# A change to a kernel

A Trainium2 kernel in Tile. Each change is traced through the code before it is run; then its result is given, and at the end why.

## The inputs

From the reference program:

~~~python
D_MODEL = 1024
BATCH = 1
SEQ = 512
DEPTH = 1
N_META = 16
EPS = 1e-6
D_FF = 2816
MLA_HEADS = 8
MLA_Q_RANK = 256
MLA_KV_RANK = 128
MLA_NOPE = 64
MLA_ROPE = 32
MLA_V = 64
ROPE_THETA = 10000.0
Q_BLOCK = 128
GDN_HEADS = 8
GDN_DK = 64
GDN_DV = 64
CONV_K = 4
CHUNK = 64
SPLITS = (MLA_Q_RANK, MLA_KV_RANK, MLA_ROPE,
          GDN_HEADS * GDN_DK, GDN_HEADS * GDN_DK, GDN_HEADS * GDN_DV,
          GDN_HEADS, GDN_HEADS, GDN_HEADS * GDN_DV,
          D_MODEL, D_MODEL)
D_IN = sum(SPLITS)
GDN_CONV_CH = 2 * GDN_HEADS * GDN_DK + GDN_HEADS * GDN_DV
HEAD_DIM = 64
D_MIX = D_MODEL
A_HEADS = D_MIX // 2 // HEAD_DIM
A_KV = A_HEADS // 4
B_HEADS = D_MIX // 2 // HEAD_DIM
B_KV = B_HEADS // 4
D_A = A_HEADS * HEAD_DIM
D_B = B_HEADS * HEAD_DIM
KV_A = A_KV * HEAD_DIM
KV_B = B_KV * HEAD_DIM
N_HEADS_TOTAL = A_HEADS + B_HEADS
SWA_WINDOW = 128
ATTN_BLOCK = 128
CMP_LEN = 32
CMP_STRIDE = 16
CMP_HIDDEN = 256
SEL_LEN = 64
SEL_TOPK = 16
NSA_WINDOW = 512
NSA_Q_CHUNK = 32
def setup_inputs(seed=0):
    out = dict(first_inputs(seed))
    for name, value in second_inputs(seed + 1).items():
        if name != "x":
            out[name + "_2"] = value
    return out
def setup_inputs(seed=0):
    import zlib
    import numpy as np
    out = dict(_drawn_inputs(seed))
    spreads = {}
    factors = {'ffn1_norm': 5.821,
     'mix_norm': 4.563,
     'q_norm': 8.0,
     'kv_norm': 8.0,
     'gdn_norm': 7.908,
     'ffn2_norm': 7.483,
     'final_norm': 2.902,
     'b_ada_2': 8.0,
     'norm_gain_2': 5.818,
     'b_nsa_gate_2': 8.0,
     'q_gain_a_2': 8.0,
     'k_gain_a_2': 8.0,
     'sinks_2': 49.783,
     'q_gain_b_2': 8.0,
     'k_gain_cmp_2': 8.0,
     'k_gain_sel_2': 8.0,
     'k_gain_win_2': 8.0,
     'cmp_pos_k_2': 8.0,
     'cmp_pos_v_2': 3.282,
     'w_cmp_k1_2': 5.766,
     'w_cmp_k2_2': 5.322,
     'rel_bias_2': 4.322}
    for name, (base, spread) in spreads.items():
        noise = np.random.default_rng([zlib.crc32(name.encode()), seed]).standard_normal(out[name].shape)
        drawn = base * np.exp(spread * noise) if base else spread * noise
        out[name] = __import__('jax').numpy.asarray(drawn.astype(out[name].dtype))
    for name, factor in factors.items():
        out[name] = (out[name] * factor).astype(out[name].dtype)
    return out
~~~

## The kernel

This version passes the check below. Parts that the changes do not touch are left out, as marked.

~~~python
import math
from contextlib import ExitStack
from itertools import chain
import numpy as np
import concourse.bass as bass
import concourse.tile as tile
from concourse import mybir
F32 = mybir.dt.float32
F32R = mybir.dt.float32r
U8 = mybir.dt.uint8
AF = mybir.ActivationFunctionType
ALU = mybir.AluOpType
# ... lines 13 to 15 left out
NM = 16
S = 512
NT = S + NM
D = 1024
KD = 8
FF = 2816
KF = FF // 128
HF = KF // 2
EPS = 1e-6
BIG = 1e30
# ... lines 26 to 28 left out
FULL = [(0, 512)]
# ... lines 30 to 36 left out
def _vec(v):
    return np.ascontiguousarray(v.reshape(-1, 128).T)
class Pack:
    def __init__(self):
        self.parts, self.at, self.n = [], {}, 0
    def add(self, name, a):
        a = np.asarray(a, np.float32).reshape(128, -1)
        self.at[name] = (self.n, a.shape[1])
        self.parts.append(a)
        self.n += a.shape[1]
# ... lines 47 to 53 left out
def shape_constants():
# ... lines 55 to 77 left out
    cmp_ = np.zeros((128, 4, 32), np.float32)
# ... lines 79 to 105 left out
def prep(inp):
# ... lines 107 to 120 left out
    for n in WIN_ORDER:
        key = n.rstrip("0123456789")
        j = int(n[len(key):] or 0)
        blocks.append(seg[key][:, 128 * j:128 * j + 128].reshape(KD, 128, 128).transpose(1, 0, 2))
    a["win"] = np.ascontiguousarray(np.stack(blocks))
    wq = f("w_uq")[0].reshape(256, 8, 96)
    wq = np.concatenate([wq, wq[:, :, 80:], wq[:, :, 64:80]], 2).reshape(2, 128, 1024)
    wk = f("w_ukv")[0].reshape(128, 8, 128)
    a["wml"] = np.ascontiguousarray(np.stack([np.concatenate([wq[0, :, 256 * p:256 * p + 256], wq[1, :, 256 * p:256 * p + 256],
                                                              wk[:, 2 * p, :64], wk[:, 2 * p + 1, :64]], 1) for p in range(4)]))
    a["wmv"] = np.ascontiguousarray(wk[:, :, 64:].reshape(128, 512))
# ... lines 132 to 138 stand in the diff
    seg = {n: w[:, o[i]:o[i + 1]] for i, n in enumerate(names)}
    a["w2t"] = np.ascontiguousarray(np.concatenate([seg[n] for n in ["qa", "ka", "va", "ks", "vs", "qb", "kw", "vw", "gb"]], 1)
# ... lines 141 to 148 stand in the diff
    for n in ("ffn1_norm", "mix_norm", "q_norm", "kv_norm", "ffn2_norm"):
        v.add(n, _vec(f(n)[0]))
    v.add("final_norm", _vec(f("final_norm")))
# ... lines 152 to 158 stand in the diff
        v.add(n, np.concatenate([f(n)[0], f(n)[0]]))
    for n in "kv":
        v.add("pos" + n, f(f"cmp_pos_{n}_2")[0].reshape(16, 2, 64).transpose(1, 2, 0))
    a["vec"] = v.get()
    packs, masks = shape_constants()
    cat = {}
    for i, c in enumerate(packs):
# ... lines 166 to 169 left out
def weave(main, side=(), rate=1.0, fill=(), fill_rate=0.0):
    side, due, fdue = iter(side), 0.0, 0.0
    for _ in main:
        due, fdue = due + rate, fdue + fill_rate
        while due >= 1:
            next(side, None)
            due -= 1
        while fdue >= 1:
            next(fill, None)
            fdue -= 1
    for _ in side:
        fdue += fill_rate
        while fdue >= 1:
            next(fill, None)
            fdue -= 1
def body(tc, A, out, VAT, CAT, tap=lambda name, ap: None):
    nc = tc.nc
    V, SC, G, T, SY = nc.vector, nc.scalar, nc.gpsimd, nc.tensor, nc.sync
    es = ExitStack()
    def pool(name, bufs=1, side="left", st=es, **k):
        return st.enter_context(tc.tile_pool(name=name, bufs=bufs, side=side, **k))
    def scope():
        st = ExitStack()
        es.callback(st.close)
        return st
# ... lines 195 to 197 left out
    wp = pool("weights")
    big = pool("big")
    sm = pool("small", 3)
# ... lines 201 to 205 left out
    C = lambda n: col(cst, CAT, n)
    W = lambda n, j=None: col(vec, VAT, n, j)
    ident, ones = C("ident"), C("ones")
# ... lines 209 to 211 left out
    SY.dma_start(out=vec, in_=A["vec"])
    turn = {}
    ALL = "01234567"
    def bank(group=ALL):
        i = turn.get(group, 0)
        turn[group] = i + 1
        b = group[i % len(group)]
        return psum.tile([128, 512], F32, tag="b" + b, name="b" + b)
    feed, fed = [], []
    HW = 640
    def split_weights(src, shape):
        n = int(np.prod(shape[1:]))
        raw = wp.tile([128, 1024], F32, tag="wraw", name="wraw", bufs=RAWS)
        def view(t, dims):
            t = t[:, :int(np.prod(dims))]
            return t.rearrange("p (a b) -> p a b", a=dims[0]) if len(dims) == 2 else t
        SY.dma_start(out=view(raw, shape[1:]), in_=src)
        pieces = [(0, shape[1:])]
        if len(shape) == 3 and shape[1] > 1:
            h = (shape[1] + 1) // 2
# ... lines 232 to 242 stand in the diff
                opened.append(split_weights(*feed.pop(0)))
            piece = next(opened[0], None)
            if piece is None:
                opened.pop()
                continue
            hi, lo, raw, w, views = piece
            SC.activation(hi[:, :w], raw, AF.Copy)
# ... lines 250 to 256 stand in the diff
            n = min(step, K - o)
            feed.append((src[:, o:o + n], (128, n, 128)))
    def split_x(hi, lo, src, scale=None):
        if scale is None:
            SC.activation(hi, src, AF.Copy)
            V.tensor_sub(lo, src, hi.bitcast(F32))
        else:
            SC.activation(hi, src, AF.Copy, scale=scale)
            V.scalar_tensor_tensor(lo, src, scale, hi.bitcast(F32), op0=ALU.mult, op1=ALU.subtract)
    def mm3(ps, wh, wl, xh, xl, start, stop):
        T.matmul(ps, lhsT=wh, rhs=xh, start=start, stop=False)
        T.matmul(ps, lhsT=wh, rhs=xl, start=False, stop=False)
        T.matmul(ps, lhsT=wl, rhs=xh, start=False, stop=stop)
    def parts(hi, lo, cols):
        return [(hi[:, :, o:o + w], lo[:, :, o:o + w]) for o, w in cols]
    def mm_steps(banks, K, xs):
        one = len(banks) > 1 and banks[0].tensor is banks[1].tensor
        k = 0
        while k < K:
            wh, wl = next_w()
# ... lines 277 to 286 left out
    def mm_block(*args):
        for _ in mm_steps(*args):
            pass
    def rpow(dst, src):
        G.tensor_tensor(out=dst, in0=src, in1=C("mhalf")[0:src.shape[0], 0:src.shape[1]], op=ALU.pow)
    def token_rsqrt(acc, blocks, nfeat, name, grp=ALL):
# ... lines 293 to 304 left out
    def rows(dst, r, meta, grp=ALL):
        dg = sm.tile([128, 4, 128], F32, tag="diag", name="diag", bufs=1)
        V.tensor_tensor(out=dg, in0=ident.unsqueeze(1).to_broadcast([128, 4, 128]),
                        in1=r[:, 0:4].unsqueeze(2).to_broadcast([128, 4, 128]), op=ALU.mult)
        p = bank(grp)
        T.matmul(p, lhsT=ones, rhs=dg.rearrange("p a b -> p (a b)"), start=True, stop=True)
        o = NM if meta else 0
        SC.activation(dst[:, o:o + S], p, AF.Copy)
        if meta:
            d2 = sm.tile([NM, NM], F32, tag="diag2", name="diag2", bufs=1)
            V.tensor_scalar(d2, ident[:NM, :NM], r[:NM, 4:5], None, op0=ALU.mult)
            p2 = bank(grp)
            T.matmul(p2[:, :NM], lhsT=ones[:NM, :], rhs=d2, start=True, stop=True)
            SC.activation(dst[:, 0:NM], p2[:, :NM], AF.Copy)
    def add_square(acc, src, first, tp):
        if first:
            SC.activation(acc, src, AF.Square)
        else:
# ... lines 323 to 340 stand in the diff
            gh = gp.tile([128, HF, n_tok], F32R, name="gh")
            gl = gp.tile([128, HF, n_tok], F32R, name="gl")
            turn[ALL] = 0
            for hf in range(2):
                late = None
                for m in range(HF):
                    pg = [bank() for _ in halves]
                    mm_block(pg, KD, xs)
                    if late:
                        next(sc, None)
                        late()
                    pu = [bank() for _ in halves]
                    mm_block(pu, KD, xs)
                    def gated(m=m, pg=pg, pu=pu):
                        g = tp.tile([128, n_tok], F32, tag="g", name="g")
                        u = tp.tile([128, n_tok], F32, tag="u", name="u")
                        t = tp.tile([128, n_tok], F32, tag="t", name="t")
                        for b, (o, w) in zip(pg, halves):
                            V.tensor_mul(g[:, o:o + w], b[:, :w], R[:, o:o + w])
                        SC.activation(t, g, AF.Tanh, scale=0.5)
                        for b, (o, w) in zip(pu, halves):
                            V.tensor_mul(u[:, o:o + w], b[:, :w], R[:, o:o + w])
                        V.scalar_tensor_tensor(g, t, 1.0, g, op0=ALU.add, op1=ALU.mult)
                        V.tensor_mul(u, u, g)
                        split_x(gh[:, m], gl[:, m], u)
                    if hf == m == 0:
                        sc, late = scales(), gated
                        next(sc)
                    else:
# ... lines 370 to 383 stand in the diff
    X = [None, None]
    for i in (1, 0):
        xp = pool(f"xg{i}", side="right", st=(xst, xbst)[i])
        X[i] = tuple(xp.tile([128, KD, HALVES[i][1]], F32R, name=f"x{c}{i}") for c in "hl")
# ... lines 388 to 393 stand in the diff
    for k0, n in ((0, 1), (1, 1), (2, 2), (4, 2), (6, 2)):
        SY.dma_start(out=hT[:, k0:k0 + n], in_=A["xT"][:, k0:k0 + n])
        if k0 in (0, 2):
            prefetch(1 + k0 // 2)
        for k in range(k0, k0 + n):
            split_all(k, "ffn1_norm")
    SY.dma_start(out=cst, in_=A["cst0"])
    def scales1():
        for k in range(KD):
            add_square(accq, hT[:, k], k == 0, sm)
# ... lines 404 to 410 stand in the diff
    for m in range(KD):
        split_all(m, "mix_norm")
        SY.dma_start(out=hD[:, m], in_=hT[:, m, NM:])
    tap("h1", hT)
    if tap("stop1", None):
        return es.close()
    hst.close()
    bD = dram.tile([16, 384], F32, name="bD")
    def distances(tp):
        c5 = tp.tile([128, 768], F32, name="c5", bufs=1)
        SY.dma_start(out=c5[:16], in_=A["cst3"][:16, 768:])
        oh = tp.tile([32, 768], F32, name="oh", bufs=1)
        SY.dma_start(out=oh, in_=A["cst3"][:32, 0:768])
        rel = tp.tile([32, 16], F32, name="rel", bufs=1)
        SY.dma_start(out=rel, in_=A["rel"])
# ... lines 426 to 461 left out
    XF = [(X[0][0][:, :, NM:], X[0][1][:, :, NM:]), X[1]]
    HF_ = [(0, 256), (256, 256)]
    def win(name, banks, tp, cin=None, half=None):
# ... lines 465 to 467 left out
        xs = X if every else XF if half is None else [XF[half]]
        if every or half is not None:
            pp = [bank(banks) for _ in xs]
        else:
            p = bank(banks)
            pp = [p[:, o:o + w] for o, w in HF_]
        yield from mm_steps(pp, KD, xs)
        yield True
        def scaled(dst, r=slice(0, 128)):
# ... lines 477 to 488 left out
            t = tp.tile([128, NT], F32, tag="ct", name="ct")
            SC.activation(t, y, AF.Tanh, scale=0.5)
            V.scalar_tensor_tensor(s2[:, i], t, 1.0, y, op0=ALU.add, op1=ALU.mult)
        elif key == "ba":
            scaled(ba, slice(0, 16))
            scaled(krope, slice(64, 128))
# ... lines 495 to 498 left out
        elif key == "z":
            zr = tp.tile([128, S], F32, tag="gr", name="zr")
            scaled(zr)
            t = tp.tile([128, S], F32, tag="gt", name="zt")
            SC.activation(t, zr, AF.Tanh, scale=0.5)
# ... lines 504 to 509 stand in the diff
            SC.activation(gr, gr, AF.Tanh, scale=0.5)
            SY.dma_start(out=thD[:, j + (8 if key == "gg" else 0), o:o + w], in_=gr)
    N_FIRST = 13
    RATE0, RATE1, RATE2, RATE3 = 0.8, 0.7, 1.5, 2.0
    with ExitStack() as st:
        tp = pool("conv_t", 2, side="right", st=st)
        cins = [tp.tile([128, NT + 3], F32, name=f"cin{i}", bufs=1) for i in range(3)]
        for c in cins:
            V.memset(c[:, 0:3], 0.0)
        def mask(lv):
            mf = gtp.tile([128, 2, 128], F32, tag="gt", name="mf")
            SY.dma_start(out=mf, in_=A["msk"][:, lv])
# ... lines 522 to 540 left out
    hb = lambda ap, n=64: ap.unsqueeze(2).to_broadcast([ap.shape[0], ap.shape[1], n])
    v3 = lambda ap, n: ap.rearrange("p (a b) -> p a b", a=n)
    bk = {"side": "4567", "tree": ("2", "3")}
    def latent():
        grp = bk["side"]
        aq = sm.tile([128, NT], F32, tag="sq", name="aq", bufs=2)
        SC.activation(aq[:, :S], cq[:, 0], AF.Square)
        aq2 = sm.tile([128, NT], F32, tag="sq", name="aq2", bufs=2)
# ... lines 549 to 552 left out
        akv = sm.tile([128, NT], F32, tag="sq", name="akv", bufs=2)
# ... lines 554 to 579 left out
    SY.dma_start(out=cg, in_=A["cst1"])
# ... lines 581 to 597 left out
    def rates():
# ... lines 599 to 604 left out
        V.tensor_scalar(beta, beta, 0.5, 0.5, op0=ALU.mult, op1=ALU.add)
        V.tensor_tensor(out=sa, in0=pv[:, :, 8:16], in1=bc4(W("dt_bias"), 5), op=ALU.add)
        yield
        SC.activation(e1, sa, AF.Abs)
        SC.activation(e1, e1, AF.Exp, scale=-1.0)
        V.tensor_scalar(e2, e1, 2.0, None, op0=ALU.add)
# ... lines 611 to 618 left out
        V.tensor_scalar(sa, sa, 0.0, None, op0=ALU.max)
        V.scalar_tensor_tensor(sa, se, 2.0, sa, op0=ALU.mult, op1=ALU.add)
# ... lines 621 to 634 left out
        gl = ge[:, 64:96].rearrange("p (b j r) -> p b j r", b=4, r=2)
# ... lines 636 to 640 left out
        V.tensor_scalar(hbeta, beta, 0.5, None, op0=ALU.mult)
# ... lines 642 to 645 left out
    def tl(nm, bufs=1, meta=False):
# ... lines 647 to 650 left out
    def chunk_inputs(b, d):
# ... lines 652 to 661 left out
        sq = tl("sqt")
# ... lines 663 to 667 left out
        if not meta:
# ... lines 669 to 672 left out
            sq = tl("sqt")
# ... lines 674 to 692 left out
        todo = [("kT", kn, 2), ("nkT", nkb, 1)]
# ... lines 694 to 700 left out
        for nm, src, bufs in todo:
# ... lines 702 to 709 left out
    def tree_inputs(b, d, qs=(0, 1)):
# ... lines 711 to 753 left out
    def tree(b, d):
# ... lines 755 to 759 left out
        for lv in range(1, levels):
            last = lv == levels - 1
# ... lines 762 to 798 left out
    def scan(b, d):
# ... lines 800 to 836 left out
        sq = tl("sqt")
# ... lines 838 to 850 left out
        V.tensor_scalar(ss[:, 0:8], ss[:, 0:8], 1.0 / 64, EPS, op0=ALU.mult, op1=ALU.add)
        rpow(rs[:, 0:8], ss[:, 0:8])
        V.tensor_tensor(out=v3(ot, 8), in0=v3(ot, 8), in1=hb(rs[:, 0:8]), op=ALU.mult)
        yield
        p = bank(bk["side"])
        for j in range(4):
            T.transpose(p[:, j * 128:j * 128 + 128], ot[:, j * 128:j * 128 + 128], ident)
        V.tensor_tensor(out=og[:, :, b * 128:b * 128 + 128], in0=v3(p, 4), in1=zs[:, :, b * 128:b * 128 + 128], op=ALU.mult)
        yield
    D_ = {b: {} for b in (4, 0, 1, 2, 3)}
    side = chain(rates(), chunk_inputs(4, D_[4]), latent(), tree_inputs(4, D_[4]), tree(4, D_[4]), scan(4, D_[4]), chunk_inputs(0, D_[0]))
# ... lines 862 to 867 stand in the diff
        return es.close()
    bk.update(side="456", tree=("01", "23"))
    with ExitStack() as st:
        pools[True] = pool("gdn_b", 1, side="right", st=st)
        fill = gates(1, pools[True], "7")
        weave(tree_inputs(0, D_[0], (0,)), tree_inputs(0, D_[0], (1,)), 1.0, fill, RATE1)
        for b in range(4):
            side = [scan(b - 1, D_[b - 1])] if b else []
            if b < 3:
                side += [chunk_inputs(b + 1, D_[b + 1]), tree_inputs(b + 1, D_[b + 1])]
            weave(tree(b, D_[b]), chain(*side), RATE2, fill, RATE1)
        weave(scan(3, D_[3]), (), 0, fill, RATE3)
        for _ in fill:
# ... lines 881 to 887 left out
    QB, SB, TB, OB = "01", "234", "56", "7"
# ... lines 889 to 893 left out
    SY.dma_start(out=causal, in_=A["cst2"][:, NT:])
# ... lines 895 to 907 left out
    def project(h):
# ... lines 909 to 911 left out
        wh, wl = wm[0]
# ... lines 913 to 927 left out
    def scores(hp, d):
        d["pn"] = []
        for h in (2 * hp, 2 * hp + 1):
# ... lines 931 to 934 left out
            for i in (3, 2, 1, 0):
                nk = NM + 128 * (i + 1)
                parts = [(0, nk)] if nk <= 512 else [(0, 264), (264, 264)]
# ... lines 938 to 945 left out
                last = len(parts) - 1
# ... lines 947 to 953 left out
    def outputs(hp, d):
# ... lines 955 to 958 left out
        for par in range(2):
            pm = bank(TB)
# ... lines 961 to 1011 left out
    def merge_gdn():
# ... lines 1013 to 1017 left out
        for m in range(KD):
            p = bank("01")
            yield from mm_steps([p], 4, [(ogh, ogl)])
            V.scalar_tensor_tensor(yg[:, m], yg[:, m], 1.0, p, op0=ALU.add, op1=ALU.mult)
    weave(merge_gdn(), outputs(3, hd_[3]), 0.8)
    wst.close()
    tap("om", om)
    if tap("stop4", None):
        return es.close()
    x2st, h2st = scope(), scope()
    x2p = pool("xg2", side="right", st=x2st)
    xh = x2p.tile([128, KD, S], F32R, name="xh2")
# ... lines 1030 to 1035 stand in the diff
        mh, ml = tp.tile([128, KD, S], F32R, name="mh"), tp.tile([128, KD, S], F32R, name="ml")
        for j in range(4):
            split_x(omh[:, j], oml[:, j], om[:, j])
        for m in range(KD):
            ta = tp.tile([128, S], F32, tag="ta", name="ta", bufs=2)
            SY.dma_start(out=ta, in_=thD[:, m])
            p = bank()
            mm_block([p], 4, [(omh, oml)])
# ... lines 1044 to 1048 left out
        for m in range(KD):
# ... lines 1050 to 1052 left out
            add_square(accq[:, :S], h2[:, m], m == 0, sm)
            split_x(xh[:, m], xl[:, m], h2[:, m], W("ffn2_norm", m))
    m1st.close()
    gst.close()
    XS = [(128 * i, 128) for i in range(4)]
    def scales2():
        r = token_rsqrt(accq, XS, D, "r3", "6")
        yield
        rows(R, r, False, "7")
    tap("h2", h2)
    if tap("stop5", None):
# ... lines 1064 to 1098 stand in the diff
    tok(1536, 280)
    for i in range(2, 4):
        feed_block(A["w2f"][i], KD)
# ... lines 1102 to 1155 stand in the diff
        yield
        rows(accq, ssv[:, 4:8], False, "7")
        yield
        for m in range(KD):
            V.scalar_tensor_tensor(h2[:, m], h2[:, m], W("final_norm", m), accx, op0=ALU.mult, op1=ALU.mult)
            SY.dma_start(out=xD[:, m], in_=h2[:, m])
            yield
    KAh, KAl, KWh, KWl, KSh, KSl = ([bp.tile([128, n], F32R, name=f"{nm}{g}") for g in range(2)] for nm, n in
                                    (("KAh", S), ("KAl", S), ("KWh", S), ("KWl", S), ("KSh", S + 32), ("KSl", S + 32)))
    VT = {nm: bp.tile([128, 4, 128], F32, name=nm) for nm in ("va", "vs", "vw")}
    qan = bp.tile([128, 4, 512], F32, name="qan")
    qbn = bp.tile([128, 4, 512], F32, name="qbn")
    zz = bp.tile([128, 8, S], F32, name="zz")
    GB = bp.tile([128, 4, 24], F32, name="GB")
    VC = [bp.tile([128, 4, 64], F32, name=f"vc{g}") for g in range(2)]
    for t in VC:
        G.memset(t, 0.0)
    qga = bp.tile([128, 2], F32, name="qga")
    V.tensor_scalar(qga[:, 0:1], W("q_gain_a_2", 0), -0.125, None, op0=ALU.mult)
    V.tensor_scalar(qga[:, 1:2], W("q_gain_b_2", 0), -0.125, None, op0=ALU.mult)
    nsink = bp.tile([128, 8], F32, name="nsink")
    V.tensor_scalar(nsink, W("sinks_2"), -1.0, None, op0=ALU.mult)
# ... lines 1178 to 1188 stand in the diff
                    T.matmul(pp[tb][:, :n], lhsT=xl[:, k, t], rhs=wh[:, 0], start=False, stop=k == 7)
                yield
        def head_norm(ps, n):
            sq = tp.tile([128, 512], F32, tag="hsq", name="hsq")
            r = tp.tile([128, 16], F32, tag="hr", name="hr", bufs=4)
            o = 0
            for p in ps:
                w = p.shape[1]
                SC.activation(sq[:, o:o + w], p, AF.Square)
                o += w
            V.reduce_sum(r[:, 0:n], v3(sq[:, :o], n), axis=AX.X)
            V.tensor_scalar(r[:, 0:n], r[:, 0:n], 1.0 / 64, EPS, op0=ALU.mult, op1=ALU.add)
            rpow(r[:, 8:8 + n], r[:, 0:n])
            return r[:, 8:8 + n]
# ... lines 1203 to 1228 left out
        def post_kw(pp):
            rr = []
            for tb in range(4):
                V.tensor_add(GB[:, tb], pp[tb][:, 256:280], W("b_nsa_gate_2"))
                rr.append(head_norm([pp[tb][:, 0:128]], 2))
                SC.activation(VT["vw"][:, tb], pp[tb][:, 128:256], AF.Copy)
                yield
            SC.activation(GB, GB, AF.Tanh, scale=0.5)
            V.tensor_scalar(GB, GB, 0.5, 0.5, op0=ALU.mult, op1=ALU.add)
            V.tensor_scalar(GB[:, 0, 0:24:3], GB[:, 0, 0:24:3], C("rowok"), None, op0=ALU.mult)
            kw = []
            yield from keys(pp, 0, rr, kw)
            p = bank(TG)
            T.matmul(p[:, 0:96], lhsT=C("flip"), rhs=GB.rearrange("p a b -> p (a b)"), start=True, stop=True)
# ... lines 1243 to 1253 stand in the diff
            yield from mm_steps([p], KD, [(xh, xl)])
            kt = tp.tile([128, S], F32, tag="kt", name="kt")
            SC.activation(kt, p, AF.Copy)
            k2 = tp.tile([128, 2, S], F32, tag="kc2", name="kc2")
            G.memset(k2[64:128, :, S - 1:S], 0.0)
            for g in range(2):
                SY.dma_start(out=k2[0:64, g], in_=kt[64 * g:64 * g + 64])
                SY.dma_start(out=k2[64:128, g, 0:S - 1], in_=kt[64 * g:64 * g + 64, 1:S])
            w2 = tp.tile([128, 2, 64], F32, tag="wc2", name="wc2")
            SY.dma_start(out=w2, in_=A["wc2" + "kv"[i]])
            cmp_.append((k2, w2))
        def flat_c(i):
            fl = tp.tile([128, 16, 2, 32], F32, tag="fl", name="fl", bufs=1)
            G.memset(fl[:, :, :, 31:32], 0.0)
            pos = W("pos" + "kv"[i])
            for g in range(2):
                src = cmp_[i][0][:, g].rearrange("p (n c s) -> p c n s", n=32, c=8, s=2)[:, :, :, 0]
                for u in range(2):
                    V.tensor_tensor(out=fl[:, 8 * u:8 * u + 8, g, 0:31], in0=src[:, :, u:u + 31],
                                    in1=hb(pos[:, 8 * u:8 * u + 8], 31), op=ALU.add)
                yield
            fh = tp.tile([128, 1024], F32R, tag="fh", name="fh")
            fo = tp.tile([128, 1024], F32R, tag="fo", name="fo")
# ... lines 1277 to 1309 stand in the diff
                        V.tensor_copy(VC[g][32 * j:32 * j + 32, j], p[32 * g:32 * g + 32, :64])
                yield
                return
            sq = tp.tile([64, 64], F32, tag="csq", name="csq")
            r = tp.tile([64, 4], F32, tag="cr", name="cr")
            SC.activation(sq, p[:64, :64], AF.Square, accum_out=r[:, 0:1])
            V.tensor_scalar(r[:, 1:2], r[:, 0:1], 1.0 / 64, EPS, op0=ALU.mult, op1=ALU.add)
            rpow(r[:, 2:3], r[:, 1:2])
            yield
            kd = tp.tile([64, 2, 64], F32, tag="kd", name="kd")
            for a in range(2):
                V.tensor_scalar(kd[:, a], p[:64, :64], r[:, 2:3], None, op0=ALU.mult)
            yield
            p = bank(TG)
            T.transpose(p[:, 0:64], kd.rearrange("p a b -> p (a b)"), ident[:64, :64])
            for g in range(2):
                split_x(KSh[g][:, 0:32], KSl[g][:, 0:32], p[:, 32 * g:32 * g + 32], W("k_gain_cmp_2", 0))
            yield
        def gate_z(i, grp):
            p = bank(grp)
            yield from mm_steps([p], KD, [(xh, xl)])
# ... lines 1331 to 1353 stand in the diff
    tap("qan", qan); tap("qbn", qbn); tap("zz", zz); tap("GB", GB)
    tap("ks0", KSh[0].bitcast(F32)); tap("ks1", KSh[1].bitcast(F32)); tap("vc0", VC[0]); tap("vc1", VC[1])
    if tap("stop8", None):
        return es.close()
    yst = scope()
    yp = pool("y", st=yst)
# ... lines 1360 to 1365 left out
    with ExitStack() as st:
        tp = pool("at_t", 1, st=st)
# ... lines 1368 to 1384 left out
            qh = tp.tile([128, S], F32R, tag="qs", name="qh", bufs=4)
            ql = tp.tile([128, S], F32R, tag="qs", name="ql", bufs=4)
            split_x(qh, ql, p, qga[:, 0:1])
            shared[hp] = qh, ql
        def queries_b(hp):
            p = queries(qbn, hp)
            qs = []
            for par in range(2):
                q = tp.tile([128, S], F32R, tag="qs", name="qs", bufs=4)
                hi, lo = rs[par], rs[1 - par]
# ... lines 1395 to 1398 left out
        def scores_a(hp, d):
# ... lines 1400 to 1407 left out
            for par in range(2):
# ... lines 1409 to 1416 left out
                for i in (3, 2, 1, 0):
# ... lines 1418 to 1420 left out
                    qs = slice(i * 128, i * 128 + 128)
                    p = bank(SG)
                    mm3(p[:, c0:256], qh[rs[par], qs], ql[rs[par], qs], KAh[g][rs[par], k0:k1], KAl[g][rs[par], k0:k1], True, True)
                    V.tensor_tensor_reduce(out=pn[:, i, c0:256], in0=p[:, c0:256], in1=ba_[par][:, c0:256], op0=ALU.add, op1=ALU.min,
                                           scale=1.0, scalar=nsink[:, h:h + 1], accum_out=mx[:, i:i + 1])
# ... lines 1426 to 1451 left out
        bias = [tp.tile([128, 512], F32, name=f"bias{i}") for i in range(4)]
# ... lines 1453 to 1455 left out
        def scores_b(hp, br, d):
# ... lines 1457 to 1463 left out
            for par in range(2):
# ... lines 1465 to 1475 left out
                for i in (3, 2, 1, 0):
                    nk = 128 * (i + 1)
                    parts = [(0, off + nk)] if off + nk <= 512 else [(0, 272), (272, 272)]
                    m_ = lambda k: mx[:, k, i:i + 1]
                    for n_, (o, w) in enumerate(parts):
# ... lines 1481 to 1484 left out
                        if skip:
                            V.tensor_tensor_reduce(out=pc[:, i], in0=p[:, :32], in1=cmpm[:, i], op0=ALU.add, op1=ALU.min,
                                                   scale=1.0, scalar=BIG, accum_out=m_(0))
                        a, z = o + skip - off, o + w - off
                        V.tensor_tensor_reduce(out=pn[:, i, a:z], in0=p[:, skip:w], in1=bt[par][:, 512 - nk + a:512 - nk + z],
                                               op0=ALU.add, op1=ALU.min, scale=1.0, scalar=BIG if n_ == 0 else m_(2),
                                               accum_out=m_(2) if n_ < len(parts) - 1 else m_(1))
# ... lines 1492 to 1574 left out
def kernel(**inputs):
# ... lines 1576 to 1579 left out
    feeds, A = {}, {}
    for name, a in arrays.items():
        key = f"in_{name}_dram"
        feeds[key] = np.ascontiguousarray(a)
        A[name] = nc.dram_tensor(key, a.shape, mybir.dt.from_np(a.dtype), kind="ExternalInput").ap()
# ... lines 1585 to 1589 left out
~~~

## The check

Each version is built for the chip and then run in the instruction-level simulator with its race detector on. The run must end, and the outputs must be finite and agree with the reference within bounds. A version can fail by a data race, a semaphore race, a deadlock, NaN or inf, wrong values, a read of memory that it has not written, or a refusal by the build. The simulator fills memory that was never written with NaN and refuses most reads of bytes that still belong to an earlier tile. Tile gives a tile its slot at its first write; tiles of one tag take their slots in the order in which the code first writes them, while other ready work may be reordered; a deadlock over slots is found when the kernel is built. The race detector takes semaphore waits and drains, with what follows from them, as order. Queue order serves between TensorE's matmuls and transposes, except in the row-tile case below; on another engine it does not order a compute instruction's write after an earlier compute instruction's read, whatever the distance. It also counts as data races, when nothing orders them, two engines on one PSUM bank and 32-partition quadrant, reads included; two matmuls from different row tiles of one tiling mode into one bank and quadrant; and two Pool instructions in which different Q7 cores both read or both write the same 16 partitions, the cores being counted from each operand's start partition. A wait on an engine's compute instruction covers its earlier compute instructions. Most reads of SBUF or PSUM bytes last written under another tensor's name are refused, padding included.

## Change 1, to the kernel above

~~~diff
--- before.py
+++ after.py
@@ -132,7 +132,8 @@
     a["wmo"] = _cols(f("w_mla_o")[0], KD)
     a["wgo"] = _cols(f("w_gdn_o")[0], KD)
     a["wo"] = _cols(f("w_out")[0], KD)
-    a["wada"] = np.ascontiguousarray(f("w_ada_2")[0].reshape(KD, 128, 3072))
+    a["wada"] = np.ascontiguousarray(f("w_ada_2")[0].T.reshape(24, 128, D))
+    a["crow"] = np.ascontiguousarray(np.broadcast_to(f("c_2")[0][None], (128, D)))
     w = f("w_in_2")[0]
     o = np.cumsum([0, 512, 128, 128, 512, 512, 128, 128, 128, 128, 128, 128, 512, 24])
     names = ["qa", "ka", "va", "za", "qb", "kc", "vc", "ks", "vs", "kw", "vw", "zb", "gb"]
@@ -141,8 +142,8 @@
                                     .reshape(KD, 128, 512 * 3 + 280))
     a["w2f"] = _cols(np.concatenate([seg[n] for n in ["kc", "vc", "za", "zb"]], 1), 10)
     a["wo2"] = _cols(f("w_out_2")[0], KD)
+    a["wc1"] = np.ascontiguousarray(np.concatenate([f(f"w_cmp_{n}1_2")[0].reshape(16, 128, 256) for n in "kv"], 2).transpose(1, 0, 2))
     for n in "kv":
-        a["wc1" + n] = np.ascontiguousarray(f(f"w_cmp_{n}1_2")[0].reshape(16, 128, 256).transpose(1, 0, 2))
         a["wc2" + n] = np.ascontiguousarray(f(f"w_cmp_{n}2_2")[0].reshape(2, 128, 64).transpose(1, 0, 2))
     a["rel"] = np.ascontiguousarray(f("rel_bias_2"))
     v = Pack()
@@ -152,7 +153,6 @@
     v.add("conv", f("conv_w")[0].T.reshape(12, 128, 4).transpose(1, 0, 2))
     for n in ("a_log", "dt_bias", "sinks_2", "b_nsa_gate_2"):
         v.add(n, np.broadcast_to(f(n)[0][None], (128, f(n).shape[1])))
-    v.add("c", _vec(f("c_2")[0]))
     v.add("bada", _vec(f("b_ada_2")[0]))
     v.add("ng2", _vec(f("norm_gain_2")[0]))
     for n in ("gdn_norm", "q_gain_a_2", "k_gain_a_2", "q_gain_b_2", "k_gain_cmp_2", "k_gain_sel_2", "k_gain_win_2"):
@@ -232,11 +232,16 @@
             pieces = [(0, (h, shape[2])), (h * shape[2], (shape[1] - h, shape[2]))]
         for o, dims in pieces:
             n = int(np.prod(dims))
-            hi = wp.tile([128, HW], F32R, tag="whi", name="whi", bufs=HALF)
-            lo = wp.tile([128, HW], F32R, tag="wlo", name="wlo", bufs=HALF)
+            made[0] += 1
+            more = extra[0] is not None and made[0] % (HALF + 1) == 0
+            hi, lo = [extra[0].tile([128, HW], F32R, tag=t + "x", name=t + "x", bufs=1) if more else
+                      wp.tile([128, HW], F32R, tag=t, name=t, bufs=HALF) for t in ("whi", "wlo")]
             yield hi, lo, raw[:, o:o + n], n, [view(t, dims) for t in (hi, lo)]
     RAWS, HALF, AHEAD = 3, 3, 2
     opened = []
+    extra, made = [None], [0]
+    def close_extra():
+        extra[0] = None
     def prefetch(n):
         while len(fed) < n and (feed or opened):
             if not opened:
@@ -250,7 +255,7 @@
             V.tensor_sub(lo[:, :w], raw, hi[:, :w].bitcast(F32))
             fed.append(views)
     def next_w():
-        prefetch(AHEAD + 1)
+        prefetch(AHEAD + 1 + (extra[0] is not None))
         return fed.pop(0)
     def feed_block(src, K, step=8):
         for o in range(0, K, step):
@@ -323,18 +328,20 @@
             q = tp.tile([128, src.shape[1]], F32, tag="sq", name="sq", bufs=2)
             SC.activation(q, src, AF.Square)
             V.tensor_add(acc, acc, q)
+    N_ENDS = 3
+    ENDS = [(0, 256), (256, 256)]
     def feed_ffn(n):
         for hf in range(2):
             for m in range(HF):
                 for q in range(2):
                     feed_block(A["wgu" + n][hf * HF + m, q], KD, 8 if feed else 4)
-            for m in range(KD):
-                feed_block(A["wdn" + n][m, :, hf * HF:(hf + 1) * HF], HF)
+            for m in list(range(KD)) + (list(range(KD - N_ENDS, KD)) if n == "2" and hf == 1 else []):
+                feed_block(A["wdn" + n][m, :, hf * HF:(hf + 1) * HF], HF, 6)
     feed_ffn("1")
     GATES = [f"g{c}{i}" for c in "mg" for i in range(8)]
     for name in WIN_ORDER + GATES:
         feed_block(A["win"][WIN_ORDER.index(name)], KD)
-    def ffn(h, n_tok, halves, xs, scales, done, step=None):
+    def ffn(h, n_tok, halves, xs, scales, done, step=None, ends=()):
         with ExitStack() as st:
             gp = pool("ffn_g", st=st)
             tp = pool("ffn_t", 2, st=st)
@@ -370,14 +377,17 @@
                         late = gated()
                     if step:
                         step()
-                for m in range(KD):
-                    pd = [bank() for _ in halves]
-                    mm_block(pd, HF, parts(gh, gl, halves))
-                    for b, (o, w) in zip(pd, halves):
+                todo = [(m, halves) for m in range(KD)]
+                if hf == 1 and ends:
+                    todo = todo[:-N_ENDS] + [(m, [e]) for e in ends for m in range(KD - N_ENDS, KD)]
+                for m, cols in todo:
+                    pd = [bank() for _ in cols]
+                    mm_block(pd, HF, parts(gh, gl, cols))
+                    for b, (o, w) in zip(pd, cols):
                         hs = h[:, m, o:o + w]
                         V.scalar_tensor_tensor(hs, b[:, :w], 0.25, hs, op0=ALU.mult, op1=ALU.add)
                     if hf == 1:
-                        done(m, tp)
+                        done(m, tp, cols[0][0], sum(w for _, w in cols))
     R = big.tile([128, NT], F32, name="R")
     accq = big.tile([128, NT], F32, name="accq")
     xbst, xst = scope(), scope()
@@ -388,6 +398,8 @@
     def split_all(k, name):
         for (hi, lo), (o, w) in zip(X, HALVES):
             split_x(hi[:, k], lo[:, k], hT[:, k, o:o + w], W(name, k))
+    wxst = scope()
+    extra[0] = pool("weights_x1", side="right", st=wxst)
     warm = sm.tile([128, 8], F32, tag="tv", name="warm")
     V.memset(warm, 0.0)
     SC.activation(warm, warm, AF.Tanh)
@@ -404,7 +416,7 @@
         r = token_rsqrt(accq, XB + [MB], D, "r1", "6")
         yield
         rows(R, r, True, "7")
-    def next1(m, tp):
+    def next1(m, tp, o, w):
         add_square(accq, hT[:, m], m == 0, tp)
     ffn(hT, NT, HALVES, X, scales1, next1)
     hD = dram.tile([128, KD, S], F32, name="hD")
@@ -504,6 +516,8 @@
             V.scalar_tensor_tensor(zs[:, j], t, 1.0, zr, op0=ALU.add, op1=ALU.mult)
             G.tensor_scalar(zs[:, j], zs[:, j], W("gdn_norm", 0), 0.5, op0=ALU.mult, op1=ALU.mult)
         else:
+            if name == "gg6" and half == 0:
+                close_extra()
             o, w = HF_[half]
             gr = tp.tile([128, w], F32, tag="ga", name="gr", bufs=3)
             V.tensor_mul(gr, pp[0][:, :w], R[:, NM + o:NM + o + w])
@@ -862,6 +876,7 @@
     gates = lambda half, tp, banks: chain(*[win(n, banks, tp, None, half) for n in GATES])
     weave(chain(*[win(n, "01", gtp) for n in WIN_ORDER[N_FIRST:-16]], gates(0, gtp, "01")), side, RATE0)
     ost.close()
+    wxst.close()
     xst.close()
     tap("s2", s2); tap("krope", krope[64:128]); tap("ba", ba); tap("zs", zs)
     if tap("stop2", None):
@@ -1030,6 +1045,7 @@
     xl = x2p.tile([128, KD, S], F32R, name="xl2")
     h2p = pool("h2", side="right", st=h2st)
     h2 = h2p.tile([128, KD, S], F32, name="h2")
+    extra[0] = pool("weights_x2", side="right", st=h2st)
     with ExitStack() as st:
         tp = pool("merge", 1, st=st)
         omh, oml = tp.tile([128, 4, S], F32R, name="omh"), tp.tile([128, 4, S], F32R, name="oml")
@@ -1064,35 +1080,42 @@
         return es.close()
     ast = scope()
     apl = pool("ada", side="right", st=ast)
-    madd = apl.tile([128, 3, 1024], F32, name="madd")
-    csil = apl.tile([128, 8], F32, name="csil")
-    SC.activation(csil, W("c"), AF.Tanh, scale=0.5)
+    mdp = pool("mod")
+    mod = mdp.tile([128, 24], F32, name="mod")
+    csil = apl.tile([128, D], F32, name="csil")
+    ct = apl.tile([128, D], F32, tag="wada", name="ct", bufs=3)
+    SY.dma_start(out=ct, in_=A["crow"])
+    SC.activation(csil, ct, AF.Tanh, scale=0.5)
     V.tensor_scalar(csil, csil, 0.5, 0.5, op0=ALU.mult, op1=ALU.add)
-    V.tensor_mul(csil, csil, W("c"))
-    ada_todo = [(k, q) for k in range(KD) for q in range(3)]
+    V.tensor_mul(csil, csil, ct)
+    ada_todo = list(range(24))
     def ada_step():
         if not ada_todo:
             return
-        k, q = ada_todo.pop(0)
-        raw = apl.tile([128, 1024], F32, tag="wada", name="wada", bufs=2)
-        SY.dma_start(out=raw, in_=A["wada"][k, :, q * 1024:(q + 1) * 1024])
-        if k == 0:
-            V.tensor_scalar(madd[:, q], raw, csil[:, 0:1], None, op0=ALU.mult)
-        else:
-            V.scalar_tensor_tensor(madd[:, q], raw, csil[:, k:k + 1], madd[:, q], op0=ALU.mult, op1=ALU.add)
-    mdp = pool("mod")
+        q = ada_todo.pop(0)
+        raw = apl.tile([128, D], F32, tag="wada", name="wada", bufs=3)
+        SY.dma_start(out=raw, in_=A["wada"][q])
+        V.tensor_tensor_reduce(out=raw, in0=raw, in1=csil, op0=ALU.mult, op1=ALU.add, scale=1.0, scalar=0.0,
+                               accum_out=mod[:, q:q + 1])
     accx = accq[:, :S]
     accf = mdp.tile([128, S], F32, name="accf")
-    def next2(m, tp):
-        add_square(accx, h2[:, m], m == 0, tp)
-        q = tp.tile([128, S], F32, tag="sq", name="sqf", bufs=2)
-        SC.activation(q, h2[:, m], AF.Square, scale=W("final_norm", m))
+    def next2(m, tp, o, w):
+        c = slice(o, o + w)
+        add_square(accx[:, c], h2[:, m, c], m == 0, tp)
+        q = tp.tile([128, S], F32, tag="sq", name="sqf", bufs=2)[:, :w]
+        SC.activation(q, h2[:, m, c], AF.Square, scale=W("final_norm", m))
         if m == 0:
             V.tensor_copy(accf, q)
         else:
-            V.tensor_add(accf, accf, q)
+            V.tensor_add(accf[:, c], accf[:, c], q)
+        if o and m < KD - 1:
+            next(halves2[0])
+        if m == KD - 1 and not o:
+            halves2.append(stats(0))
+            halves2.append(stats(1))
     tok = lambda c0, n: [feed.append((A["w2t"][2 * k:2 * k + 2, :, c0:c0 + n].rearrange("k p c -> p k c"), (128, 2, n)))
                          for k in range(4)]
+    tok(512, 512)
     tok(512, 512)
     for i in range(2):
         feed_block(A["w2f"][i], KD)
@@ -1102,54 +1125,70 @@
     tok(0, 512)
     for i in range(4):
         feed_block(A["w2f"][4 + i], KD)
-        for c in range(2):
-            c4 = 8 * (i % 2) + 4 * c
-            feed.append((A["wc1" + "kv"[i // 2]][:, c4:c4 + 4], (128, 4, 256)))
+        for c in range(4 * i, 4 * i + 4, 2):
+            feed.append((A["wc1"][:, c:c + 2], (128, 2, 512)))
     tok(1024, 512)
     for i in range(8, 10):
         feed_block(A["w2f"][i], KD)
     for m in range(KD):
         feed_block(A["wo2"][m], KD)
-    mod = mdp.tile([128, 24], F32, name="mod")
     g2 = mdp.tile([128, 8], F32, name="g2")
     hgate = mdp.tile([128, 8], F32, name="hgate")
-    def modulation(qs, p):
-        for q in qs:
-            T.matmul(p[:, q:q + 1], lhsT=madd[:, q // 8, (q % 8) * 128:(q % 8) * 128 + 128], rhs=ones[:, 0:1], start=True, stop=True)
     steps = []
     def step2():
         steps.append(1)
-        ada_step()
-        if len(steps) > 3:
+        if len(steps) > 2:
             ada_step()
-    ffn(h2, S, FULL, [(xh, xl)], scales2, next2, step2)
+            ada_step()
+        if len(steps) == HF:
+            modulated()
+    ssv = mdp.tile([128, 8], F32, name="ssv")
+    rf = mdp.tile([128, 8], F32, name="rf")
+    halves2 = []
+    def modulated():
+        V.tensor_add(mod, mod, W("bada"))
+        V.scalar_tensor_tensor(g2, mod[:, 8:16], 1.0, W("ng2"), op0=ALU.add, op1=ALU.mult)
+        V.tensor_mul(g2, g2, W("final_norm"))
+        V.tensor_scalar(hgate, mod[:, 16:24], 0.5, None, op0=ALU.mult)
+    def stats(e):
+        o, w = ENDS[e]
+        c = slice(o, o + w)
+        j0, j1 = slice(2 * e, 2 * e + 2), slice(4 + 2 * e, 6 + 2 * e)
+        p = bank("6")
+        for j in (2 * e, 2 * e + 1):
+            t = slice(128 * j, 128 * j + 128)
+            T.matmul(p[:, j:j + 1], lhsT=accx[:, t], rhs=ones[:, 0:1], start=True, stop=True)
+            T.matmul(p[:, 4 + j:5 + j], lhsT=accf[:, t], rhs=ones[:, 0:1], start=True, stop=True)
+        V.tensor_scalar(ssv[:, j0], p[:, j0], 1.0 / D, EPS, op0=ALU.mult, op1=ALU.add)
+        V.tensor_scalar(ssv[:, j1], p[:, j1], 1.0 / D, None, op0=ALU.mult)
+        V.scalar_tensor_tensor(ssv[:, j1], ssv[:, j0], EPS, ssv[:, j1], op0=ALU.mult, op1=ALU.add)
+        rpow(rf[:, j0], ssv[:, j1])
+        dg = sm.tile([128, 4, 128], F32, tag="diag", name="diag", bufs=1)[:, 0:2]
+        V.tensor_tensor(out=dg, in0=ident.unsqueeze(1).to_broadcast([128, 2, 128]),
+                        in1=rf[:, j0].unsqueeze(2).to_broadcast([128, 2, 128]), op=ALU.mult)
+        yield
+        p = bank("7")
+        T.matmul(p[:, :w], lhsT=ones, rhs=dg.rearrange("p a b -> p (a b)"), start=True, stop=True)
+        SC.activation(R[:, c], p[:, :w], AF.Copy)
+        yield
+        for m in range(KD):
+            a = sm.tile([128, NT], F32, tag="sq", name="hm", bufs=2)[:, :w]
+            if m % 2:
+                G.tensor_scalar(a, h2[:, m, c], g2[:, m:m + 1], 1.0, op0=ALU.mult, op1=ALU.mult)
+                G.tensor_tensor(out=a, in0=a, in1=R[:, c], op=ALU.mult)
+            else:
+                V.scalar_tensor_tensor(a, h2[:, m, c], g2[:, m:m + 1], p[:, :w], op0=ALU.mult, op1=ALU.mult)
+            SC.activation(xh[:, m, c], a, AF.Identity, bias=mod[:, m:m + 1])
+            V.scalar_tensor_tensor(xl[:, m, c], a, mod[:, m:m + 1], xh[:, m, c].bitcast(F32), op0=ALU.add, op1=ALU.subtract)
+            if m % 2:
+                yield
+    ffn(h2, S, FULL, [(xh, xl)], scales2, next2, step2, ENDS)
     tap("h3", h2)
     if tap("stop6", None):
         return es.close()
+    weave(halves2[0])
     bp = pool("b2")
-    pm, p = bank("5"), bank("6")
-    modulation(range(14), pm)
-    for j, (o, n) in enumerate(XS):
-        T.matmul(p[:, j:j + 1], lhsT=accx[:, o:o + n], rhs=ones[:, 0:1], start=True, stop=True)
-        T.matmul(p[:, 4 + j:5 + j], lhsT=accf[:, o:o + n], rhs=ones[:, 0:1], start=True, stop=True)
-    modulation(range(14, 24), pm)
-    ssv = bp.tile([128, 8], F32, name="ssv")
-    rf = bp.tile([128, 8], F32, name="rf")
-    V.tensor_scalar(ssv[:, 0:4], p[:, 0:4], 1.0 / D, EPS, op0=ALU.mult, op1=ALU.add)
-    V.tensor_scalar(ssv[:, 4:8], p[:, 4:8], 1.0 / D, None, op0=ALU.mult)
-    V.scalar_tensor_tensor(ssv[:, 4:8], ssv[:, 0:4], EPS, ssv[:, 4:8], op0=ALU.mult, op1=ALU.add)
-    rpow(rf[:, 4:8], ssv[:, 4:8])
-    V.tensor_add(mod, pm[:, 0:24], W("bada"))
-    V.scalar_tensor_tensor(g2, mod[:, 8:16], 1.0, W("ng2"), op0=ALU.add, op1=ALU.mult)
-    V.tensor_mul(g2, g2, W("final_norm"))
-    rows(R, rf[:, 4:8], False, "7")
-    V.tensor_scalar(hgate, mod[:, 16:24], 0.5, None, op0=ALU.mult)
     ast.close()
-    for m in range(KD):
-        a = sm.tile([128, NT], F32, tag="sq", name="hm", bufs=2)[:, :S]
-        V.scalar_tensor_tensor(a, h2[:, m], g2[:, m:m + 1], R[:, :S], op0=ALU.mult, op1=ALU.mult)
-        SC.activation(xh[:, m], a, AF.Identity, bias=mod[:, m:m + 1])
-        V.scalar_tensor_tensor(xl[:, m], a, mod[:, m:m + 1], xh[:, m].bitcast(F32), op0=ALU.add, op1=ALU.subtract)
     xD = dram.tile([128, KD, S], F32, name="xD")
     def residual():
         rpow(ssv[:, 4:8], ssv[:, 0:4])
@@ -1178,11 +1217,12 @@
     TG = "67"
     with ExitStack() as st:
         tp = pool("pr_t", 2, st=st)
-        def tok_group(n, pp, grp):
-            pp += [bank(grp) for _ in range(4)]
+        def tok_group(n, pp, grp, tbs=range(4)):
+            if not pp:
+                pp += [bank(grp) for _ in range(4)]
             for k in range(KD):
                 wh, wl = next_w()
-                for tb in range(4):
+                for tb in tbs:
                     t = slice(tb * 128, tb * 128 + 128)
                     T.matmul(pp[tb][:, :n], lhsT=xh[:, k, t], rhs=wh[:, 0], start=k == 0, stop=False)
                     T.matmul(pp[tb][:, :n], lhsT=xh[:, k, t], rhs=wl[:, 0], start=False, stop=False)
@@ -1243,11 +1283,14 @@
             V.tensor_copy(GB, v3(p[:, 0:96], 4))
             yield from keys_t(kw, KWh, KWl, 0, W("k_gain_win_2", 0))
         def post_q(pp, dst):
-            for tb in range(4):
-                r = head_norm([pp[tb]], 8)
-                yield
-                V.tensor_tensor(out=v3(dst[:, tb], 8), in0=v3(pp[tb], 8), in1=hb(r), op=ALU.mult)
-                yield
+            r = []
+            for tb in range(5):
+                if tb < 4:
+                    r.append(head_norm([pp[tb]], 8))
+                    yield
+                if tb:
+                    V.tensor_tensor(out=v3(dst[:, tb - 1], 8), in0=v3(pp[tb - 1], 8), in1=hb(r[tb - 1]), op=ALU.mult)
+                    yield
         cmp_ = []
         def raw_c(i):
             p = bank("45")
@@ -1277,33 +1320,34 @@
             split_x(fh, fo, fl.rearrange("p a b c -> p (a b c)"))
             cmp_[i] += (fh, fo)
             yield
-        def first_c(i):
+        def first_c(hd):
             p = bank("4")
-            fh, fo = cmp_[i][2:]
-            for c2 in range(8):
+            for c in range(16):
                 wh, wl = next_w()
-                for c in range(2):
-                    cc = 2 * c2 + c
-                    ls = slice(cc * 64, cc * 64 + 64)
-                    T.matmul(p[:64, :256], lhsT=fh[:, ls], rhs=wh[:, c], start=cc == 0, stop=False)
-                    T.matmul(p[:64, :256], lhsT=fh[:, ls], rhs=wl[:, c], start=False, stop=False)
-                    T.matmul(p[:64, :256], lhsT=fo[:, ls], rhs=wh[:, c], start=False, stop=cc == 15)
-                yield
-            hd = tp.tile([64, 256], F32, tag="hd", name="hd")
-            SC.activation(hd, p[:64, :256], AF.Tanh, scale=0.5)
-            V.scalar_tensor_tensor(hd, hd, 1.0, p[:64, :256], op0=ALU.add, op1=ALU.mult)
-            cmp_[i] += (hd,)
-        def second_c(i):
-            w2, hd = cmp_[i][1], cmp_[i][4]
+                ls = slice(c * 64, c * 64 + 64)
+                for i in range(2):
+                    cs = slice(256 * i, 256 * i + 256)
+                    for x, w, last in ((2, wh, False), (2, wl, False), (3, wh, c == 15 and i == 1)):
+                        T.matmul(p[:64, cs], lhsT=cmp_[i][x][:, ls], rhs=w[:, 0, cs], start=c == i == 0 and x == 2 and w is wh, stop=last)
+                yield
+            h = tp.tile([64, 512], F32, tag="hd", name="hd", bufs=1)
+            SC.activation(h, p[:64], AF.Tanh, scale=0.5)
+            V.scalar_tensor_tensor(h, h, 1.0, p[:64], op0=ALU.add, op1=ALU.mult)
+            hd.append(h)
+        def second_c(hd):
+            p = bank(TG)
+            for c in range(4):
+                T.transpose(p[:, c * 64:c * 64 + 64], hd[0][:, c * 128:c * 128 + 128], ident[:64, :64])
+            hT_ = tp.tile([128, 256], F32, tag="hdT", name="hdT", bufs=1)
+            SC.activation(hT_, p[:, 0:256], AF.Copy, scale=0.5)
+            yield
+            for i in (1, 0):
+                yield from second_of(i, hT_)
+        def second_of(i, hT_):
+            w2 = cmp_[i][1]
             p = bank(TG)
             for c in range(2):
-                T.transpose(p[:, c * 64:c * 64 + 64], hd[:, c * 128:c * 128 + 128], ident[:64, :64])
-            hT_ = tp.tile([128, 128], F32, tag="hdT", name="hdT")
-            SC.activation(hT_, p[:, 0:128], AF.Copy, scale=0.5)
-            yield
-            p = bank(TG)
-            for c in range(2):
-                T.matmul(p[:64, :64], lhsT=hT_[:, c * 64:c * 64 + 64], rhs=w2[:, c], start=c == 0, stop=c == 1)
+                T.matmul(p[:64, :64], lhsT=hT_[:, (2 * i + c) * 64:(2 * i + c) * 64 + 64], rhs=w2[:, c], start=c == 0, stop=c == 1)
             if i == 1:
                 for g in range(2):
                     for j in range(4):
@@ -1331,23 +1375,25 @@
             t = tp.tile([128, S], F32, tag="kt", name="zt")
             SC.activation(t, p, AF.Tanh, scale=0.5)
             V.scalar_tensor_tensor(zz[:, i], t, 1.0, p, op0=ALU.add, op1=ALU.mult)
-        def mixed():
-            for i in range(2):
-                f = first_c(i)
-                for j in range(2):
-                    yield from gate_z(2 + 2 * i + j, "5")
-                    for _ in range(4):
-                        next(f)
-                        yield
-                next(f, None)
+        def mixed(hd):
+            f = first_c(hd)
+            for j in range(4):
+                yield from gate_z(2 + j, "5")
+                for _ in range(4):
+                    next(f)
+                    yield
+            next(f, None)
         kv, kw, qa, qb = [], [], [], []
-        weave(tok_group(512, kv, "0123"))
+        weave(tok_group(512, kv, "0123", (0, 1)), halves2[1], 1.0)
+        weave(tok_group(512, kv, "0123", (2, 3)))
         weave(chain(raw_c(0), raw_c(1)), post_kv(kv), 2.4)
         weave(tok_group(280, kw, "0123"), chain(flat_c(0), flat_c(1)), 0.7)
         weave(chain(gate_z(0, "45"), gate_z(1, "45")), post_kw(kw), 1.3)
         weave(tok_group(512, qa, "0123"), residual(), 1.1)
-        weave(mixed(), post_q(qa, qan), 0.5)
-        weave(tok_group(512, qb, "0123"), chain(second_c(0), second_c(1)), 0.9)
+        hd = []
+        weave(mixed(hd), post_q(qa, qan), 0.5)
+        weave(tok_group(512, qb, "0123"), second_c(hd), 0.9)
+        close_extra()
         weave(chain(gate_z(6, "45"), gate_z(7, "45")), post_q(qb, qbn), 1.0)
     h2st.close()
     x2st.close()
~~~

### Trace

1. Hunks in order.
- `prep`: `wada` becomes [24,128,1024], transposed; new `crow` [128,1024]; `wc1` joins k and v as [128,16,512]; "c" leaves `vec`.
- `split_weights`, `next_w`: every fourth piece goes to tags `whix`/`wlox` (bufs 1) of `extra[0]`; prefetch depth 4 while it is open.
- `feed_ffn`, `ffn`: `wdn` step 6; FFN 2 runs m = 5, 6, 7 once per entry of `ENDS`; `done` takes `o, w`.
- Pool `weights_x1`, `close_extra()` at "gg6", `wxst.close()`; pool `weights_x2`.
- ada block: `mod` [128,24] filled one column per `ada_step`; `wada` bufs 3; `next2` on column slices.
- Feed: `tok(512, 512)` twice, `wc1` as (128,2,512).
- `step2`, `modulated`, `stats` (banks 6, 7; `ssv`, `rf`, `diag`, `R`, `xh`, `xl`).
- `tok_group` with `tbs`; `post_q` skewed; `first_c` (bank 4), `second_c`, `mixed`, the weaves.

2. Piece sizes. `wdn`: K = 11 at step 6 gives entries of 6 and 5, raw 768 and 640 of 1024 columns, pieces 3+3 and 3+2, at most 384 of `HW` = 640. `wc1`: raw 1024, two pieces of (1,512). All fit.

3. Can a piece in `weights_x1` be read after `wxst.close()`? FFN 1 makes 4 + 43×2 = 90 `wgu` pieces and 16×4 = 64 `wdn` pieces, 154 in all. Each `win` block adds 2. `close_extra()` runs after gg6's `mm_steps`, when `fed` holds three pieces: two of gg7 and one that outlives the pool. That one has index 154 + 2L + 1 (L = length of `WIN_ORDER`, definition left out). The index is odd, so `made[0] % 4 == 0` is false and it sits in `whi`. At the second `close_extra()` the three held pieces belong to `gate_z(6)` and `gate_z(7)`, which run before `h2st.close()`. The side of the `hT` pool is left out, so the pool nesting of `weights_x1` is not judged.

4. Slots. Four consecutive indices hold one multiple of 4: three `whi` slots plus one `whix`. When `weights_x2` opens, a fourth `whi` tile may be asked for once; it waits for the oldest piece, whose matmuls need only that piece and their x operands, so no cycle forms.

5. FFN 2 tail. The feed order for hf = 1 is 0..7, 5, 6, 7. `todo` is m = 0..4 full, (5,6,7) on (0,256), (5,6,7) on (256,256): eleven blocks matching eleven feeds. `V.tensor_copy(accf, q)` at m = 0 has w = 512. `halves2` is filled at m = 7, o = 0, before `next(halves2[0])` at m = 5 and 6 with o = 256.

6. Does `pd` take bank 7 while `stats(0)` still reads `p` there? From `turn[ALL] = 0`: hf 0 takes 22 + 8 = 30 banks, hf 1 takes 22 more, so `todo` uses turns 52..62. The last three are 60, 61, 62: banks 4, 5, 6. Bank 6 of `stats(0)` is opened after turn 60 and fully read before its first `yield`, ahead of turn 62. Bank 7 is opened after turn 61 and no `pd` follows it there.

7. Who writes `mod` before its first read? The old writer `V.tensor_add(mod, pm[:, 0:24], W("bada"))` is gone. The only writer now is `accum_out=mod[:, q:q + 1]`, one column per `ada_step`, q popped in order 0..23. `step()` stands inside `for m in range(HF)`, once per m, 22 calls in all. `step2` calls `ada_step` twice only `if len(steps) > 2`.
- Calls 1, 2: nothing.
- Call 3: q = 0, 1. Call 4: q = 2, 3.
- Call 7: q = 8, 9.
- Call n: q = 2(n−3), 2(n−3)+1. Call 11: q = 16, 17.
- Calls 12, 13, 14: q = 18..23.

`if len(steps) == HF: modulated()` fires at call 11, since HF = 2816/128/2 = 11. Nine calls have written 18 columns. `V.tensor_add(mod, mod, W("bada"))` reads all 24. Columns 18..23, bytes 72..95 of each partition, have no writer earlier in program order; the three later calls come out as writes after this read, so Tile orders them behind it. The read of unwritten bytes happens on every schedule.

8. What lies in those bytes? Pool "mod" is a left pool opened after `m1st.close()`, `gst.close()` and the "merge" pool have freed their space, so the bytes were most likely last written under another tile's name, and such a read is refused. If they were never used they hold NaN; `hgate = mod[:, 16:24] * 0.5` takes six of its eight columns from there. `g2` reads `mod[:, 8:16]` and the bias reads `mod[:, 0:8]`, both written by call 10, so these two are sound.

9. ada operands. `wada[q]` row p is output feature 128q + p, multiplied by `csil` over 1024 columns and summed; `_vec` lays `bada` out the same way. `ct` takes a `wada` slot and is released after `V.tensor_mul(csil, csil, ct)`. The pool shrinks from 20 KiB to 16 KiB per partition.

10. `stats(e)`. e = 0 writes `p` columns 0, 1, 4, 5 and reads `j0` = 0:2, `j1` = 4:6; e = 1 writes 2, 3, 6, 7 and reads 2:4, 6:8. Each matmul has `start=True` and nothing accumulates. The GpSimd branch (odd m) reads `h2`, `g2` and `R[:, c]` in SBUF, all from partition 0; only the VectorE branch reads `p[:, :w]`, as its single PSUM input. `residual` reads `ssv[:, 0:4]` after both generators are drained.

11. `tok_group`. The first pass reads `xh` columns 0..255, written by `weave(halves2[0])`. `stats(1)` is drained by the closing `for _ in side` before tb = 2, 3 read columns 256..511. Eight pieces per pass match the doubled `tok(512, 512)`.

12. `first_c`. Two groups share bank 4, partitions 0..63, columns 0:256 and 256:512. Only c = i = 0, x = 2, `wh` starts. The Trainium skill, "PSUM — Partial Sum Buffer", states that a first matmul clears the bits over the whole bank on its quadrants and that a later group on disjoint columns then overwrites at its first write; it also gives the last flag no observable effect. `mixed` consumes 2 + 4 pieces four times, as fed.

13. `second_c` puts k in `hT_` columns 0:128 and v in 128:256; `(2 * i + c) * 64` picks them. `post_q` keeps two `hr` tiles alive out of four slots.

14. Weighing. Steps 2 to 6 and 9 to 13 close on printed lines; a full space sum cannot be formed, with 5 KiB added per extra pool. The fault of step 7 is certain and is met halfway through FFN 2: `modulated()` reads `mod[:, 18:24]` three calls before they are written. The forecast is a refused read of unwritten or foreign bytes.

Verdict before the run: it reads memory that it has not written, or goes out of bounds (chance of passing: 3 in 100).

### Result

The version read memory that it had not written, or went out of bounds.

~~~text
RuntimeError: Attempt to read data for sbuf tensor mod_11037 (id: 1338) accessed memory that's potentially conflicting with
  - zs_4627 (line 457, 
~~~

## Trying a fix

Step 7 found this fault: `modulated()` reads all 24 columns of `mod` after nine filling calls. The cut message names `mod_11037` and bytes of `zs_4627`, the foreign tile step 8 expected. A repair must place the call after the fourteenth step.

~~~diff
--- before.py
+++ after.py
@@ -1141,5 +1141,5 @@
             ada_step()
             ada_step()
-        if len(steps) == HF:
+        if len(steps) == HF + 3:
             modulated()
     ssv = mdp.tile([128, 8], F32, name="ssv")
~~~

HF + 3 is 14. Calls 3 to 14 make 24 calls of `ada_step`, and the test stands after them, so every column is written first. Call 14 falls in the second half's gate loop, before `stats(0)` exists, so `g2`, `hgate` and the biases are ready. No tile is added and no space changes. The remaining risk is a later fault hidden so far, in the half-column tail or the joined `wc1` group; on paper both close. Chance of passing: 82 in 100.

The patched version passed the check.

The run confirms that the build and the simulator accept the version once `modulated()` runs at call 14; the patched version was not run on a chip. The patch cures the fault. "must place the call after the fourteenth step" is too strict: the patch runs inside call 14, after its two `ada_step` calls. It moves `modulated()` three calls later. Changing the test `len(steps) > 2` alone would not repair the version: even if the filling began at call 1, eleven calls of two columns write 22 of the 24.

## Why change 1 failed

The rule that decides comes from the check: most reads of SBUF or PSUM bytes last written under another tensor's name are refused.

Before the change the add read `pm[:, 0:24]`, not `mod`, and ran after `ffn` had returned and both `modulation` calls had filled those columns.

A chip would be harmed too (not run): the code computes six of the eight columns of `hgate` from leftover bytes.

The trace in hindsight. Step 7 decided it, by the right cause; its counts hold on recount. One phrase is false: step 14 says `mod[:, 18:24]` is read "three calls before they are written"; columns 18, 19 are written one call later, 20, 21 two, 22, 23 three. Step 11 is false in one detail: `stats(1)` has six yields and `tok_group` eight, so at rate 1.0 it is drained inside the main loop of `weave`, on the seventh `next`, and the closing `for _ in side` finds nothing left; its conclusion stands. Step 14 is also wrong to say that all of steps 2 to 6 close on printed lines, since step 3 left the pool nesting of `weights_x1` unjudged. Step 8 left the state of the bytes open; the message settles it. Step 3 rested on the left-out `WIN_ORDER` and `hT` pool side, step 14 on an unformed space sum; the patched version differs from the failing one only in one condition, which settles those doubts for the build and the simulator. The trace named no second fault.

To carry over. When a change fills a tile column by column from a per-iteration callback and moves its consumer inside the same loop behind a call count, count the columns written at that call, skipped first calls included, against the columns the consumer reads.
